# A change to a kernel

A Trainium2 kernel in raw Bass. Each change is traced through the code before it is run; then its result is given, and at the end why.

## The inputs

From the reference program:

~~~python
D_MODEL = 1024
BATCH = 1
SEQ = 256
DEPTH = 2
DEC_BATCH = 1
DEC_SEQ = 64
PAST_LEN = 512
CHUNK = 64
N_A_LAYERS = DEPTH // 2
N_B_LAYERS = DEPTH - N_A_LAYERS
N_DENSE = (DEPTH + 1) // 2
N_MOE = DEPTH // 2
GDN_HEADS = 8
GDN_DK = 128
GDN_DV = 128
GDN_QK_W = GDN_HEADS * GDN_DK
GDN_V_W = GDN_HEADS * GDN_DV
GDN_CONV_DIM = 2 * GDN_QK_W + GDN_V_W
GDN_IN_W = GDN_CONV_DIM + GDN_V_W + 2 * GDN_HEADS
CONV_W = 4
FOX_HEADS = 16
FOX_HEAD_DIM = D_MODEL // FOX_HEADS
FOX_W = FOX_HEADS * FOX_HEAD_DIM
KV_PROJ_W = 2 * FOX_W + FOX_HEADS
Q_BLOCK = 128
D_FF = 2816
N_EXPERTS = 8
TOP_K = 2
D_FF_EXPERT = 2816
NORM_EPS = 1e-6
kernel_name = "yoco_gdn_fox_stream_step"
~~~

The reference program's inputs, by name, type and shape:

~~~text
x_prompt: float32 [1, 256, 1024]
x_sample: float32 [1, 64, 1024]
c_prompt: float32 [1, 1024]
c_sample: float32 [1, 1024]
cache_k: float32 [1, 512, 16, 64]
cache_v: float32 [1, 512, 16, 64]
cache_logf: float32 [1, 512, 16]
state_delta: float32 [1, 1, 8, 128, 128]
state_conv: float32 [1, 1, 3, 3072]
ada_w: float32 [2, 1024, 6144]
ada_b: float32 [2, 6144]
pre_mix_g: float32 [2, 1024]
post_mix_g: float32 [2, 1024]
pre_ffn_g: float32 [2, 1024]
post_ffn_g: float32 [2, 1024]
gdn_w_in: float32 [1, 1024, 4112]
gdn_conv_w: float32 [1, 4, 3072]
gdn_a_log: float32 [1, 8]
gdn_dt_bias: float32 [1, 8]
gdn_o_gain: float32 [1, 128]
gdn_w_out: float32 [1, 1024, 1024]
kv_norm_g: float32 [1024]
kv_ada_w: float32 [1024, 2048]
kv_ada_b: float32 [2048]
kv_w: float32 [1024, 2064]
kv_b_f: float32 [16]
fox_w_q: float32 [1, 1024, 1024]
fox_w_o: float32 [1, 1024, 1024]
ffn_w_gate: float32 [1, 1024, 2816]
ffn_w_up: float32 [1, 1024, 2816]
ffn_w_down: float32 [1, 2816, 1024]
moe_router_w: float32 [1, 1024, 8]
moe_router_b: float32 [1, 8]
moe_w_gate: float32 [1, 8, 1024, 2816]
moe_w_up: float32 [1, 8, 1024, 2816]
moe_w_down: float32 [1, 8, 2816, 1024]
~~~

## The kernel

This version passes the check below. Parts that the changes do not touch are left out, as marked.

~~~python
import numpy as np
import concourse.bass as bass
import concourse.mybir as mybir
from concourse.alu_op_type import AluOpType as ALU
from contextlib import ExitStack
F32 = mybir.dt.float32
F32R = mybir.dt.float32r
I32 = mybir.dt.int32
U32 = mybir.dt.uint32
ACT = mybir.ActivationFunctionType
AX = mybir.AxisListType
P = 128
D = 1024
KT = D // P
TP, TS = 256, 64
T = TP + TS
# ... lines 17 to 19 left out
H, DK = 8, 128
# ... lines 21 to 24 left out
FH, FD = 16, 64
FF = 2816
FT = FF // P
NE = 8
# ... lines 29 to 43 left out
        self.sem, self.n = sem, 0
    def take(self, count):
        before = self.n
# ... lines 47 to 50 left out
        self.sem, self.n = sem, 0
# ... lines 52 to 57 left out
def hbm_inputs(nc, arrays):
    return {name: nc.dram_tensor(f"in_{name}", a.shape, F32, kind="ExternalInput").ap() for name, a in arrays.items()}
# ... lines 60 to 125 left out
    before = {first["ffn_up"] + AHEAD: ADA_EARLY, first["kv_w"] + AHEAD: ADA_EARLY + 1}
# ... lines 127 to 132 left out
class Kernel:
    def __init__(self, nc, ctx, i, o):
# ... lines 135 to 159 left out
        self.ps = [ctx.enter_context(nc.psum_tensor(f"bank{b}", [P, 512], F32)) for b in range(8)]
# ... lines 161 to 176 left out
        self.mask = self.y_flat[:, KT * T:KT * T + 2 * P]
# ... lines 178 to 182 left out
    def sb(self, name, shape, dt=F32):
        return self.ctx.enter_context(self.nc.sbuf_tensor(name, shape, dt))
    def sem(self, name):
        return self.ctx.enter_context(self.nc.semaphore(name))
# ... lines 187 to 194 left out
    def at(self, n):
        return self.place["w", n]
    def slot(self, n):
# ... lines 198 to 201 left out
    def load_next(self, sp):
# ... lines 203 to 210 left out
        else:
            for words, cols, kts, src in self.slabs[n]:
                width = sum(part[1] for part in self.slabs[n])
                sp.dma_start(self.slab_view(self.raw, p % RAW, words, cols, kts, width), src).then_inc(full, 16)
# ... lines 215 to 228 left out
    def split_hi(self, act, n):
        words = self.used(n)
        act.wait_ge(self.raw_full[self.slot(n)], self.full_count(n))
        if n >= SPL:
            act.wait_ge(self.split_read, n - SPL + 1)
        act.activation(self.halves_of(n)[0][:, 0:words], self.raw[:, self.slot(n), 0:words], ACT.Copy).then_inc(self.hi_ready, 1)
    def split_lo(self, dve, n):
        words = self.used(n)
        dve.wait_ge(self.raw_full[self.slot(n)], self.full_count(n))
        dve.wait_ge(self.hi_ready, n + 1)
        w_hi, w_lo = self.halves_of(n)
        dve.tensor_tensor(w_lo[:, 0:words], self.raw[:, self.slot(n), 0:words], w_hi[:, 0:words], ALU.subtract).then_inc(self.raw_split, 1)
# ... lines 241 to 294 left out
    def ada_act(self, act, count=1):
        for g, j, n in self.ada_unit("act", count):
            if j == ADA_GROUP:
                act.wait_ge(self.ada_read, n)
                act.activation(self.ada_rows[:], self.ada_banks(g)[0][:], ACT.Copy).then_inc(self.ada_copied, 1)
# ... lines 300 to 312 left out
    def store(self, eng, q, dst, src):
        eng.dma_start(dst, src).then_inc(self.stores[q], 16)
# ... lines 315 to 325 left out
def setup_phase(k):
    nc, i = k.nc, k.i
    x_tok = k.y_tok
    with nc.sbuf_tensor("row_squares", [P, D], F32) as row_squares, \
            nc.sbuf_tensor("rows_a", [112, P], F32) as rows_a, \
            nc.sbuf_tensor("rows_b", [89, P], F32) as rows_b, \
            nc.sbuf_tensor("conv_rows", [7, QKV_T * P], F32) as conv_rows, \
            nc.sbuf_tensor("block_masks", [P, 6, P], F32) as masks, \
            nc.sbuf_tensor("x_squares", [P, 3], F32) as ss, nc.sbuf_tensor("x_diag", [P, 3, P], F32) as diag, \
            nc.semaphore("rows_in") as rows_in, nc.semaphore("first_in") as first_in, nc.semaphore("x_root") as root, nc.semaphore("x_diag_ready") as diag_ready, \
            nc.semaphore("small_in") as small_in, nc.semaphore("const_ready") as const_ready, \
            nc.semaphore("turned") as turned, nc.semaphore("copied") as copied, \
            nc.semaphore("c_cleared") as cleared, nc.semaphore("c_ready") as cond_ready, nc.Block() as block:
# ... lines 339 to 442 left out
        def _(act):
            run = k.act_chain.on(act)
            for dst, src in conds:
                act.dma_start(dst, src).then_inc(rows_in, 16)
            for dst, src in first:
                act.dma_start(dst, src).then_inc(first_in, 16)
            for dst, src in loads:
                act.dma_start(dst, src).then_inc(small_in, 16)
            act.wait_ge(copied, 1)
            act.wait_ge(cleared, 1)
# ... lines 453 to 469 left out
        def _(dve):
            dve.memset(ss[:], 1.0)
            dve.memset(k.c_pad[:], 0.0).then_inc(cleared, 1)
# ... lines 473 to 479 left out
            def copy(n):
                ins, width, dst = turns[n]
                dve.wait_ge(turned, n + 1)
                src = k.ps[6 + n % 2][:, 0:len(ins) * width].rearrange("p (q n) -> p q n", n=width)
                dve.tensor_copy(dst, src).then_inc(copied, 1)
# ... lines 485 to 500 left out
class Renewal:
# ... lines 502 to 538 left out
    def coefs(self, dve):
        k = self.k
        k.dve_chain.on(dve)(dve.tensor_scalar(self.k_coef[:], self.scale, 1.0, None, ALU.add))
        dve.tensor_tensor(self.k_coef[:], self.k_coef[:], self.gain.unsqueeze(2).to_broadcast([P, KT, 2]), ALU.mult).then_inc(k.sig["coef"].sem, 1)
# ... lines 543 to 553 left out
    def act(self, act):
        k, sig = self.k, self.k.sig
        act.wait_ge(sig["coef"].sem, self.coef0 + 1)
        def high(kt):
# ... lines 558 to 563 left out
            act.activation(self.hi[:, kt, :], k.yT[:, kt, :], ACT.Copy).then_inc(sig["hi"].sem, 1)
# ... lines 565 to 598 left out
def add_residual(k, eng, run, tiles):
    n = tiles.stop - tiles.start
    inv = k.squares[:, 2, :].unsqueeze(1).to_broadcast([P, n, T])
    run(eng.tensor_tensor(k.yT[:, tiles, :], k.yT[:, tiles, :], inv, ALU.mult))
    return eng.tensor_tensor(k.xT[:, tiles, :], k.xT[:, tiles, :], k.yT[:, tiles, :], ALU.add)
class Halves:
    def __init__(self, k, src, hi, lo):
        self.k, self.src, self.hi, self.lo = k, src, hi, lo
# ... lines 607 to 609 left out
    def act(self, act):
        for kt in range(KT):
            act.activation(self.hi[:, kt, :], self.src[:, kt, :], ACT.Copy).then_inc(self.k.sig["hi"].sem, 1)
    def dve(self, dve):
        for kt in range(KT):
            dve.wait_ge(self.k.sig["hi"].sem, self.hi0 + kt + 1)
            dve.tensor_tensor(self.lo[:, kt, :], self.src[:, kt, :], self.hi[:, kt, :], ALU.subtract).then_inc(self.k.sig["lo"].sem, 1)
def mixed_phase(k, n0, n_slabs, n_k, x_hi, x_lo, gate, gain, sums, renewal, row_out=None, modulation=False):
# ... lines 618 to 629 left out
    with nc.Block() as block:
# ... lines 631 to 649 left out
        def _(pe):
# ... lines 651 to 664 left out
            dense_tiles(k, pe, n0, n_slabs, n_k, x_hi, x_lo, k.ps[0:6], bank_free, half_done=sig["part"].sem, last_slab=old_sums,
                        aside=begin_modulation if modulation else None)
# ... lines 667 to 670 left out
            pe.matmul(sum_bank, k.ones[:], k.squares[:, (KT - 1) % 2, :], start=False, stop=True).then_inc(sig["part"].sem, 1)
            modulate(2 if row_out is None else 1)
            pe.wait_ge(sig["crossed"].sem, crossed0 + KT)
            pe.matmul(cross_bank, k.ones[:], cross_sum, start=True, stop=True)
            pe.wait_ge(sig["grown"].sem, grown0 + KT - 1)
            pe.matmul(grown_bank, k.ones[:], grown_sum, start=True, stop=True).then_inc(sig["part"].sem, 1)
            modulate(3)
        @block.scalar
        def _(act):
            def stats(t):
                bank = k.ps[t % 6]
                if t == KT - 2:
                    act.wait_ge(sig["part"].sem, part0 + 1)
# ... lines 684 to 689 left out
                act.activation(y_sum if t == 0 else k.squares[:, t % 2, :], bank[:, 0:T], ACT.Square).then_inc(sig["squared"].sem, 1)
# ... lines 691 to 712 left out
            act.wait_ge(sig["part"].sem, part0 + 2)
            run(act.activation(r_y, sum_bank, ACT.Ln, scale=1.0 / D, bias=k.eps[:]))
            act.activation(r_y, r_y, ACT.Exp, scale=-0.5).then_inc(sig["root"].sem, 1)
            act.wait_ge(sig["crossed"].sem, crossed0 + KT + 1)
# ... lines 717 to 719 left out
        def _(dve):
            run = k.dve_chain.on(dve)
            def sum_up(t):
# ... lines 723 to 728 left out
                if t == 0:
                    dve.tensor_tensor(cross_sum, k.yT[:, t, :], k.xT[:, t, :], ALU.mult).then_inc(sig["crossed"].sem, 1)
                else:
                    dve.wait_ge(sig["crossed"].sem, crossed0 + t)
                    run(dve.tensor_tensor(cross, k.yT[:, t, :], k.xT[:, t, :], ALU.mult))
                    dve.tensor_tensor(cross_sum, cross_sum, cross, ALU.add).then_inc(sig["crossed"].sem, 1)
# ... lines 735 to 740 left out
            dve.tensor_tensor(k.coef[:], gate, gain.unsqueeze(2).to_broadcast([P, KT, 2]), ALU.mult).then_inc(sig["coef"].sem, 1)
# ... lines 742 to 758 left out
            dve.wait_ge(sig["part"].sem, part0 + 3)
# ... lines 760 to 763 left out
            dve.tensor_scalar(cross, cross, 0.0, None, ALU.max).then_inc(sig["crossed"].sem, 1)
def dense_tiles(k, pe, n0, n_slabs, n_k, x_hi, x_lo, banks, bank_free, x_ready=None, turn=None, aside=None, half_done=None, last_slab=None):
    for s in range(n_slabs):
# ... lines 767 to 775 left out
        steps = [(half, q) for half in range(2) for q in range(n_k[g])]
        if x_ready is not None and s == 0:
            steps = [(half, q) for q in range(n_k[g]) for half in range(2)]
# ... lines 779 to 797 left out
def conv_phase(k, h32, h_hi, h_lo, qkv, z_silu, last_rows, lnb, g):
# ... lines 799 to 803 left out
    with nc.sbuf_tensor("xp", [P, 4, T + 6], F32) as xp, nc.sbuf_tensor("conv_acc", [P, 2, T + 3], F32) as acc, \
            nc.semaphore("z_ready") as z_ready, \
            nc.semaphore("xp_ready") as xp_ready, nc.semaphore("xp_ctx") as xp_ctx, nc.semaphore("conv_done") as conv_done, \
            nc.semaphore("conv_step") as conv_step, nc.semaphore("silu_done") as silu_done, \
            nc.semaphore("rows_kept") as rows_kept, nc.sbuf_tensor("gate_a", [P, 2, GC], F32) as ta, \
            nc.semaphore("ba_done") as ba_done, nc.semaphore("a_ready") as a_ready, nc.semaphore("exp_ready") as exp_ready, \
# ... lines 810 to 814 left out
        def _(sp):
            for n in range(n0 + 3, n0 + n_slabs):
                if n == n0 + RAW + 1:
                    for dst, src in k.late:
                        sp.dma_start(dst, src).then_inc(k.late_in, 16)
# ... lines 820 to 849 left out
        def _(act):
# ... lines 851 to 854 left out
            def finish(s):
                act.wait_ge(k.split_read, n0 + s + 1)
                for t in (2 * s, 2 * s + 1):
                    bank = k.ps[t % 6]
                    if t < QKV_T:
# ... lines 860 to 863 left out
                        act.activation(xp[:, t % 4, TP + 6:T + 6], bank[:, TP:T], ACT.Copy).then_inc(xp_ready, 1)
                    else:
                        act.activation(z_silu[:, t - QKV_T, :], bank[:, 0:T], ACT.Silu).then_inc(z_ready, 1)
            for kt in range(KT):
                act.wait_ge(scaled, scaled0 + kt + 1)
                act.activation(h_hi[:, kt, :], h32[:, kt, :], ACT.Copy).then_inc(hi_done, 1)
# ... lines 870 to 890 left out
        def _(dve):
            def conv(t):
# ... lines 893 to 898 left out
                for tap in range(1, CONV):
                    dve.wait_ge(conv_step, 3 * t + tap)
                    ins = dve.scalar_tensor_tensor(a, x[:, tap:tap + T + 3], w[:, tap:tap + 1], a, ALU.mult, ALU.add)
# ... lines 902 to 941 left out
def unit_phase(k, qkv):
# ... lines 943 to 949 left out
    with nc.sbuf_tensor("unit_sq", [P, 4, 512], F32) as sq, nc.sbuf_tensor("unit_inv", [P, pieces, 512], F32) as inv, \
# ... lines 951 to 956 left out
        def _(act):
            act.preload_act_table_set(LOG_EXP)
            for j in range(pieces):
                act.wait_ge(summed, summed0 + j + 1)
                act.activation(inv[:, j, :], k.ps[1 + j % 4][:], ACT.Ln, bias=k.eps[:]).then_inc(logs, 1)
            for j in range(pieces):
                act.wait_ge(logs, logs0 + j + 1)
                act.activation(inv[:, j, :], inv[:, j, :], ACT.Exp, scale=-0.5).then_inc(root, 1)
# ... lines 965 to 974 left out
        def _(dve):
# ... lines 976 to 980 left out
            for j in range(pieces):
                dve.wait_ge(root, root0 + j + 1)
                x = flat[:, j * 512:(j + 1) * 512]
                dve.scalar_tensor_tensor(x, x, DK ** -0.5 if j < pieces // 2 else 1.0, inv[:, j, :], ALU.mult, ALU.mult)
            k.ada_dve(dve, 5)
LEVELS = 5
def delta_phase(k, qkv, lnb, g, oT, z_silu, hi, lo, last_rows):
    nc, i, o = k.nc, k.i, k.o
    HALF = P // 2
# ... lines 990 to 992 left out
    with ExitStack() as mem:
        def sb(name, shape):
            return mem.enter_context(nc.sbuf_tensor(name, shape, F32))
        def sem(name):
            return mem.enter_context(nc.semaphore(name))
# ... lines 998 to 1001 left out
        heads_of = (H, H, 4)
        lt, x, w, y = ([words(1536 * n + 512 * u, heads_of[u] * HALF).rearrange("p (h n) -> p h n", n=HALF) for u in range(3)]
                       for n in range(4))
        inv = [words(6144 + 1024 * c, 1024).rearrange("p (h n) -> p h n", n=P) for c in range(2)]
        l_off = [words(8192 + 512 * c, 512)[0:HALF].rearrange("p (h n) -> p h n", n=HALF) for c in range(2)]
# ... lines 1007 to 1010 left out
            "gc_sum", "nb_ready", "gcol_exp", "ug_ready", "rows_done"))
        et_exp, et_ready, eg_ready, tail_sum, tail_ready, gram_done = (sem(n) for n in (
            "et_exp", "et_ready", "eg_ready", "tail_sum", "tail_ready", "gram_done"))
        lt_done, diag_ready, at_done, y0_ready = (sem(n) for n in ("lt_done", "diag_ready", "at_done", "y0_ready"))
        v_turned, v_ready, k_turned, k_ready, x0_turned, x0_ready = (sem(n) for n in (
            "v_turned", "v_ready", "k_turned", "k_ready", "x0_turned", "x0_ready"))
        p_done, w_ready, xy_done, xy_ready = (sem(n) for n in ("p_done", "w_ready", "xy_done", "xy_ready"))
        join_done, join_ready = sem("join_done"), sem("join_ready")
        ks_done, r_ready, u_done, u_ready, s_done, s_ready, o_done = (sem(n) for n in (
            "ks_done", "r_ready", "u_done", "u_ready", "s_done", "s_ready", "o_done"))
        state_in, cleared = sem("state_in"), sem("inv_cleared")
        sig = k.sig
        squared, squared0 = sig["squared"].sem, sig["squared"].take(5)
        gated, gated0 = sig["added"].sem, sig["added"].take(5)
        summed, summed0 = sig["summed"].sem, sig["summed"].take(5)
        logs, logs0 = sig["logs"].sem, sig["logs"].take(5)
        root, root0 = sig["root"].sem, sig["root"].take(5)
        scaled, scaled0 = sig["scaled"].sem, sig["scaled"].take(5)
        hi_done, hi_done0 = sig["hi"].sem, sig["hi"].take(5)
        lo_done, lo_done0 = sig["lo"].sem, sig["lo"].take(5)
        n_out = k.first["w_out"]
# ... lines 1032 to 1034 left out
        S = 2
# ... lines 1036 to 1039 left out
        inverse = (k_tail[S][:].rearrange("p h n -> p (h n)"), v_halves[0], v_halves[1], v_tok[S][:].rearrange("p h n -> p (h n)"), halves_of[1])
        from_bank = (b[2], b[3], b[4], b[1], b[7])
        sum_bank = (b[2], b[3], b[4], b[3], b[4])
        piece_of = ((slice(0, H), slice(TP, T)), (slice(0, 4), slice(0, P)), (slice(4, 8), slice(0, P)), (slice(0, 4), slice(P, TP)),
                    (slice(4, 8), slice(P, TP)))
        def piece(t, n):
            heads, columns = piece_of[n]
            return t[:, heads, columns]
        def shaped(a, n):
            return a.rearrange("p (h n) -> p h n", h=H if n == 0 else 4)
        cols = (slice(0, P), slice(P, TP), slice(TP, T))
# ... lines 1051 to 1056 stand in the diff
            return qkv[:, H:2 * H, cols[u]]
        def v_of(u):
            return qkv[:, 2 * H:3 * H, cols[u]]
        def at_of(u):
            return qkv[:, 2 * H:3 * H, cols[u]]
        def by64(bank, nh=H):
            return bank[:, 0:nh * HALF].rearrange("p (h n) -> p h n", n=HALF)
        def by128(bank):
            return bank[:].rearrange("p (h n) -> p h n", n=P)
        def eg_of(u):
            return eg[:, 0:H * (P, P, TS)[u]].rearrange("p (h n) -> p h n", h=H)
        def et_of(u):
            return et[:, 0:heads_of[u] * (P, P, TS)[u]].rearrange("p (h n) -> p h n", h=heads_of[u])
        def part_of(h):
# ... lines 1071 to 1078 stand in the diff
        def _(sp):
            sp.dma_start(state[1][:], i["state_delta"][0, 0].rearrange("h a e -> a h e")).then_inc(state_in, 16)
            for n in range(ADA_GROUP + 2 * SPL, ADA_EARLY * ADA_GROUP):
                k.ada_load(sp, n)
            sp.wait_ge(join_done, 2)
            k.load_through(sp, k.at(n_out + 2))
            sp.wait_ge(join_done, 4)
            sp.wait_ge(xy_ready, len(steps))
            k.load_through(sp, k.at(n_out + 3))
# ... lines 1088 to 1092 left out
        def _(pe):
            def rows(u):
# ... lines 1095 to 1097 left out
                if u < S:
                    for half in range(2):
                        last = pe.matmul(b[1 + half][:], k.ones[:], ug[:, 512 * half:512 * half + 512], start=True, stop=True)
                else:
                    for part, rs in enumerate(both):
                        pe.matmul(b[2][rs, 0:256], k.ones[rs, 0:HALF], ug[rs, 256 * part:256 * part + 256], start=True, stop=False)
                    pe.matmul(b[2][:, 0:256], k.ident[:], k.neg_mask[:].unsqueeze(1).to_broadcast([P, 4, HALF]), start=False, stop=True)
                    last = pe.matmul(b[1][:], k.ones[:], ug[:, 0:512], start=True, stop=True)
                last.then_inc(rows_done, 1)
            def gram(u):
# ... lines 1108 to 1111 left out
                if u < S:
                    for h in range(H):
                        for rs in both:
                            pe.matmul(by64(b[3])[rs, h, :], key[:, h, rs], key[:, h, rs], start=True, stop=True)
                    for h in range(H):
                        pe.matmul(by64(b[4])[lower, h, :], key[:, h, lower], key[:, h, upper], start=True, stop=True)
                    for h in range(H):
                        last = pe.matmul(by128(b[5 + h // 4])[:, h % 4, :], key[:, h, :], q[:, h, :], start=True, stop=True)
                else:
                    for bank, rhs in ((b[3], key), (b[5], q)):
                        for j in range(4):
                            for part, rs in enumerate(both):
                                h = 4 * part + j
                                last = pe.matmul(by64(bank)[rs, j, :], key[:, h, :], rhs[:, h, :], start=True, stop=True)
                last.then_inc(gram_done, 1)
            def turn(u, src, banks):
                for h in range(H):
                    if u < S:
                        last = pe.transpose(by128(banks[h // 4])[:, h % 4, :], src[:, h, :], k.ident[:])
                    else:
                        rs, j = part_of(h)
                        last = pe.matmul(by128(banks[0])[rs, j, :], src[:, h, :], k.ident[:], start=True, stop=True)
# ... lines 1134 to 1141 left out
            def turn_x(u):
                pe.wait_ge(y0_ready, u + 1)
                if u:
                    pe.wait_ge(x0_ready, u)
                else:
                    pe.wait_ge(gcol_exp, 1)
                for h in range(heads_of[u]):
                    for rs in both:
                        last = pe.matmul(by64(b[7])[rs, h, :], y[u][rs, h, :], k.ident[rs, rs], start=True, stop=True)
                last.then_inc(x0_turned, 1)
            def product(j):
# ... lines 1153 to 1167 stand in the diff
                pe.wait_ge(w_ready, j + 1)
                if j >= 2:
                    pe.wait_ge(xy_ready, j - 1)
# ... lines 1171 to 1183 stand in the diff
                bank = by64((b[7], b[2])[c])
                for h in range(H):
                    last = pe.matmul(bank[upper, h, :], l_off[c][:, h, :], x[c][lower, h, :], start=True, stop=True)
                last.then_inc(join_done, 1)
            def join(c):
                pe.wait_ge(join_ready, c + 1)
                pe.wait_ge(w_ready, len(steps))
                bank = by64((b[1], b[7])[c])
                for h in range(H):
                    last = pe.matmul(bank[lower, h, :], w[c][upper, h, :], inv[c][upper, h, HALF:P], start=True, stop=True)
# ... lines 1194 to 1198 left out
            for part, rs in enumerate(both):
# ... lines 1200 to 1220 left out
            pe.wait_ge(state_in, 16)
            pe.wait_ge(x0_ready, 3)
            for h in range(H):
                rs, j = part_of(h)
                last = pe.matmul(by128(b[7])[rs, j, :], k_of(S)[:, h, :], state[1][:, h, :], start=True, stop=True)
# ... lines 1226 to 1241 left out
            pe.wait_ge(xy_ready, len(steps))
# ... lines 1243 to 1247 left out
            pe.wait_ge(cleared, 2)
            pe.wait_ge(join_ready, 3)
            per_head((b[3], b[4]), inv[0], v_tok[0]).then_inc(u_done, 1)
# ... lines 1251 to 1269 left out
            per_head((b[1], b[7]), inv[1], v_tok[1]).then_inc(u_done, 1)
# ... lines 1271 to 1282 left out
            for half in range(2):
                for h in range(4 * half, 4 * half + 4):
                    bank = by128((b[1], b[7])[half])
# ... lines 1286 to 1297 left out
        def _(dve):
            run = k.dve_chain.on(dve)
            def decays(u):
                if u:
                    dve.wait_ge(rows_done, u)
                if u < S:
                    dve.tensor_tensor(ug.rearrange("p (h n) -> p h n", h=H), k.tri_incl[:].unsqueeze(1).to_broadcast([P, H, P]),
                                      g[:, H * u:H * u + H].unsqueeze(2).to_broadcast([P, H, P]), ALU.mult).then_inc(ug_ready, 1)
# ... lines 1306 to 1332 left out
            def decayed(u):
                dve.wait_ge(gram_done, u + 1)
                dve.wait_ge((et_ready, et_exp)[u == S], u + 1)
                e = et_of(u)
                if u < S:
                    for rs in both:
                        dve.scalar_tensor_tensor(lt[u][rs, :, :], by64(b[3])[rs, :, :], -1.0, e[rs, :, rs], ALU.mult, ALU.mult)
                    dve.scalar_tensor_tensor(l_off[u], by64(b[4])[lower, :, :], -1.0, e[lower, :, upper], ALU.mult, ALU.mult).then_inc(lt_done, 1)
# ... lines 1341 to 1344 left out
                else:
                    dve.scalar_tensor_tensor(lt[u], by64(b[3], 4), -1.0, e, ALU.mult, ALU.mult).then_inc(lt_done, 1)
# ... lines 1347 to 1351 left out
            def first(u):
                dve.wait_ge(diag_ready, u + 1)
                nh = heads_of[u]
                dve.tensor_tensor(y[u], lt[u], k.masks[:, 0, :].unsqueeze(1).to_broadcast([P, nh, HALF]), ALU.mult).then_inc(y0_ready, 1)
            def keys(u):
                dve.wait_ge(k_turned, u + 1)
                dve.wait_ge(tail_ready, u + 1)
                if u < S:
                    for half in range(2):
                        hs = slice(4 * half, 4 * half + 4)
                        last = dve.tensor_tensor(k_tail[u][:, hs, :], by128(b[3 + half]),
                                                 tail[:, u, hs].unsqueeze(2).to_broadcast([P, 4, DK]), ALU.mult)
                else:
                    last = dve.tensor_tensor(k_tail[u][:], by128(b[3]), tail[:, u, 0:4].unsqueeze(2).to_broadcast([P, 4, DK]), ALU.mult)
                last.then_inc(k_ready, 1)
            def residue(u, banks):
                for h in range(heads_of[u]):
# ... lines 1369 to 1380 left out
            for u in U:
                if u < S:
                    diffs(u)
                tails(u)
                if u < S:
# ... lines 1386 to 1388 left out
                    k.ada_dve(dve, 4)
                first(u)
                keys(u)
            dve.wait_ge(gcol_exp, 1)
            run(dve.tensor_scalar(gcol[:], gcol[:], -1.0, None, ALU.mult))
            k.ada_dve(dve, 8)
            for j, (n, u) in enumerate(steps):
                dve.wait_ge(p_done, j + 1)
# ... lines 1397 to 1403 stand in the diff
                    dve.wait_ge(ks_done, 1)
                    residue(S, (b[7],))
            k.ada_dve(dve, 1)
            k.ada_dve(dve, 5)
            dve.wait_ge(s_done, 1)
            for half in range(2):
                last = dve.tensor_copy(state[0][:, 4 * half:4 * half + 4, :], by128(b[5 + half]))
            last.then_inc(s_ready, 1)
# ... lines 1412 to 1427 left out
            add_state(1, S, state[1], last_state[1])
# ... lines 1429 to 1446 left out
        def _(pool):
            for c in range(2):
                pool.memset(inv[c][upper, :, 0:HALF], 0.0).then_inc(cleared, 1)
            pool.wait_ge(cleared, 2)
# ... lines 1451 to 1466 left out
        def _(act):
            def exps(u):
# ... lines 1469 to 1473 left out
                if u < S:
                    act.wait_ge(diff_done, u + 1)
                    last = act.activation(e, e, ACT.Exp)
                else:
                    for h in range(4):
                        last = act.activation(e[:, h, :], by64(b[2])[:, h, :], ACT.Exp, bias=nb[:, 2 * H + h:2 * H + h + 1])
                last.then_inc(et_exp, 1)
                if u < S:
# ... lines 1482 to 1487 left out
                act.activation(tail[:, u, 0:heads_of[u]], tail[:, u, 0:heads_of[u]], ACT.Exp).then_inc(tail_ready, 1)
            def values(u):
                act.wait_ge(v_turned, u + 1)
                for half in range(heads_of[u] // 4):
                    last = act.activation(v_tok[u][:, 4 * half:4 * half + 4, :], by128(b[1 + half]), ACT.Copy)
                last.then_inc(v_ready, 1)
            def first(u):
                act.wait_ge(x0_turned, u + 1)
                act.activation(x[u], by64(b[7], heads_of[u]), ACT.Copy).then_inc(x0_ready, 1)
            def rows_out(u, banks):
                for half in range(heads_of[u] // 4):
                    last = act.activation(v_tok[u][:, 4 * half:4 * half + 4, :], by128(banks[half]), ACT.Copy)
# ... lines 1500 to 1506 left out
            exps(1)
            first(0)
            values(1)
            exps(2)
            first(1)
            values(2)
            first(2)
# ... lines 1514 to 1527 stand in the diff
                    for c in range(2):
                        act.wait_ge(join_done, c + 1)
                        act.activation(w[c][upper, :, :], by64((b[7], b[2])[c])[upper, :, :], ACT.Copy).then_inc(join_ready, 1)
                    k.ada_act(act, 1)
                    k.ada_act(act, 5)
                    for c in range(2):
                        act.wait_ge(join_done, c + 3)
                        act.activation(inv[c][lower, :, HALF:P], by64((b[1], b[7])[c])[lower, :, :], ACT.Copy).then_inc(join_ready, 1)
            act.wait_ge(u_done, 1)
            rows_out(S, (b[2],))
# ... lines 1538 to 1548 left out
            def high(n):
                act.wait_ge(scaled, scaled0 + n + 1)
                act.activation(piece(hi, n), piece(oT, n), ACT.Copy).then_inc(hi_done, 1)
# ... lines 1552 to 1571 left out
def copy_phase(k, n0, n_slabs, n_k, x_hi, x_lo, dst, scale=1.0, renewal=None, rows=None, caches=None, modulation=False):
# ... lines 1573 to 1576 left out
    with nc.Block() as block:
# ... lines 1578 to 1596 left out
        def _(act):
            def finish(group):
                act.wait_ge(k.split_read, n0 + (group + 1) * len(n_k))
                for t in (2 * group, 2 * group + 1):
                    act.activation(dst[:, t, :], k.ps[t % 6][:, 0:T], ACT.Copy, scale=scale).then_inc(emptied, 1)
# ... lines 1602 to 1627 left out
def ffn_up_phase(k, h_hi, h_lo, a_hi, a_lo, renewal):
    nc, n0, n_slabs = k.nc, k.first["ffn_up"], FT
    with nc.sbuf_tensor("gate_silu", [P, 2, T], F32) as gs, \
            nc.semaphore("gate_ready") as gate_ready, nc.semaphore("a_ready") as a_ready, \
            nc.semaphore("a_hi_ready") as hi_ready, nc.semaphore("a_lo_ready") as lo_ready, nc.Block() as block:
# ... lines 1633 to 1644 left out
        def _(act):
# ... lines 1646 to 1650 left out
            def high(f):
                act.wait_ge(a_ready, f + 1)
                act.activation(a_hi[:, f, :], a32[f % 2], ACT.Copy).then_inc(hi_ready, 1)
# ... lines 1654 to 1688 left out
def value_phase(k, h_hi, h_lo, h32, v_new, logf, past_logf, neg_rows, neg_far, past_k, k_past_t, caches_in, query):
# ... lines 1690 to 1692 left out
    with nc.sbuf_tensor("lf_t", [P, 3, FH], F32) as lt, \
            nc.semaphore("lf_done") as lf_done, nc.semaphore("lf_pre") as pre, nc.semaphore("lf_ln") as ln_ready, \
            nc.semaphore("lf_ready") as ready, nc.semaphore("sums_done") as sums_done, nc.semaphore("sums_kept") as sums_kept, \
# ... lines 1696 to 1714 left out
        def _(pe):
            def rows(out, tiles, j):
                n = tiles[j][1]
                for q in range(j + 1):
                    src, nk = tiles[q]
# ... lines 1720 to 1771 left out
        def _(act):
# ... lines 1773 to 1779 left out
            for s in range(n_slabs):
# ... lines 1781 to 1783 left out
                if s == 1:
# ... lines 1785 to 1787 left out
                    act.activation(lt[:], lt[:], ACT.Ln, bias=1.0).then_inc(ln_ready, 1)
# ... lines 1789 to 1827 left out
class FarBias:
    def __init__(self, space, far, first, rest):
        self.space = space.rearrange("p t (h n) -> p (t h) n", n=PAST)
        self.far = far.rearrange("(p two) n -> two p n", two=2)
        self.first, self.rest = first, rest
    def pair(self, p):
        return self.space[:, (p - 2) % FPAIRS, :]
    def load(self, sp, p0, p1, arrived):
# ... lines 1836 to 1838 left out
        for part, rs in enumerate((slice(0, FD), slice(FD, P))):
            sp.dma_start(self.space[rs, c0:c0 + p1 - p0, :],
                         self.far[part, p0:p1, :].unsqueeze(0).to_broadcast([FD, p1 - p0, PAST])).then_inc(arrived, 16)
# ... lines 1842 to 1875 left out
def attention_phase(k, qT, k_new, k_past, v_new, v_past, caches_in, neg_rows, far_bias, mask, o_hi, o_lo, slots, cleared_in, n_next):
    nc = k.nc
    with ExitStack() as mem:
        def sb(name, shape):
            return mem.enter_context(nc.sbuf_tensor(name, shape, F32))
        def sem(name):
            return mem.enter_context(nc.semaphore(name))
# ... lines 1883 to 1887 left out
        high_copied, out_copied, cleared = sem("out_hi"), sem("out_copied"), sem("cleared")
# ... lines 1889 to 1898 left out
        def _(sp):
# ... lines 1900 to 1905 left out
            sp.dma_start(slots.rearrange("(n p) d -> p n d", p=P),
                         zero[:].unsqueeze(1).to_broadcast([P, NE * SLOTS // P, D])).then_inc(cleared_in, 16)
# ... lines 1908 to 1912 left out
        def _(pe):
# ... lines 1914 to 1965 left out
            pe.wait_ge(cleared, 1)
# ... lines 1967 to 1976 left out
        def _(dve):
            run = k.dve_chain.on(dve)
            dve.memset(pt[TS:P, :, T_NEW:T_NEW + P], 0.0).then_inc(cleared, 1)
            def shift(p):
# ... lines 1981 to 1996 left out
                take(s[:, C_PAST:SCORES], past[:], far_bias.pair(p), low[:, 4:5], low[:, 4:5]).then_inc(far_freed, 1)
# ... lines 1998 to 2019 left out
        def _(act):
# ... lines 2021 to 2026 left out
            def high(p):
                act.wait_ge(mixed, p + 1)
                act.activation(o_hi[:, p, :], out_bank(p)[:, 0:T], ACT.Copy).then_inc(high_copied, 1)
            exps(0)
            exps(1)
            for p in range(FPAIRS):
# ... lines 2033 to 2039 left out
                act.activation(w[:, T_PAST:T_NEW], b[6][:], ACT.Copy).then_inc(turned_copied, 1)
# ... lines 2041 to 2048 left out
class Caches:
    def __init__(self, k, past_k, past_logf, mask, v_new, caches_in):
        self.k, self.past_k, self.past_logf, self.mask, self.v_new, self.caches_in = k, past_k, past_logf, mask, v_new, caches_in
# ... lines 2052 to 2055 left out
    def pool(self, pool):
        run, mask = self.k.pool_chain.on(pool), self.mask
# ... lines 2058 to 2063 left out
SLOTS = ROUNDS * P
def turn_after(c):
    return 4 * (c + 1) + 1 if c < CH - 1 else UP_SLABS + 1
def moe_phase(k, mem, renewal, h32, h_tok, row, w, idx_f, idx, rounds, slots, scattered_in, y_in, final, gates_ready):
    nc, i = k.nc, k.i
    n0 = k.first["moe"]
    def sb(name, shape, dt=F32):
        return mem.enter_context(nc.sbuf_tensor(name, shape, dt))
# ... lines 2072 to 2080 left out
    with ExitStack() as sems:
        def sem(name):
            return sems.enter_context(nc.semaphore(name))
# ... lines 2084 to 2090 left out
        picked, one, two, place = (sb(n, [P, 3, NE]) for n in ("picked", "one", "two", "place"))
# ... lines 2092 to 2097 left out
        side_turned, side_turned0 = k.sig["part"].sem, k.sig["part"].take(1)
        side_kept, side_kept0 = k.sig["crossed"].sem, k.sig["crossed"].take(2)
# ... lines 2100 to 2108 left out
        both = ((slice(0, 2), P), (slice(2, 3), TS))
# ... lines 2110 to 2113 left out
        G, TB, DB, Y = k.ps[0:2], k.ps[2:4], k.ps[4:6], k.ps[6:8]
# ... lines 2115 to 2131 left out
        def _(pool):
# ... lines 2133 to 2146 left out
            def fetch(e):
                pool.indirect_dma_start(xg[:, e % 2, :], None, slots[:, :], bass.IndirectOffsetOnAxis(ap=idx[:, e:e + 1], axis=0)).then_inc(
# ... lines 2149 to 2191 left out
        def _(sp):
# ... lines 2193 to 2204 left out
            def again(r):
                for g in range(ROUND_SLABS):
# ... lines 2207 to 2209 left out
                    for words, cols, kts, src in moe_parts(i, e, j):
                        sp.dma_start(k.slab_view(k.raw, slot_n, words, cols, kts, cols), src).then_inc(k.raw_full[slot_n], 16)
# ... lines 2212 to 2215 left out
        def _(pe):
# ... lines 2217 to 2288 left out
            def run_round(r):
# ... lines 2290 to 2297 left out
                for e in range(NE):
# ... lines 2299 to 2301 left out
                    for j in range(UP_SLABS):
                        c, name, k0, kts, _, n = UP[j]
                        bank = G[name == "moe_w_up"]
# ... lines 2305 to 2335 left out
                for t, (t0, nt) in enumerate(TOKEN_TILES):
                    for n in range(2):
                        c = slice(512 * n, 512 * n + 512)
                        bank = (G, TB, Y)[t][n][0:nt, :]
# ... lines 2340 to 2343 left out
                        pe.matmul(bank, last_t[:, t0:t0 + nt], out[:, LAST % 2, c], start=(t < 2), stop=True).then_inc(told, 1)
# ... lines 2345 to 2347 left out
        def _(act):
            def high(m):
# ... lines 2350 to 2352 left out
                act.activation(h_tok[0:nt, t, half * 512:(half + 1) * 512], k.ps[KEPT[m]][0:nt, :], ACT.Copy).then_inc(tok_kept, 1)
            def x_row(m):
# ... lines 2355 to 2357 left out
                act.activation(k.x_tok[0:nt, t, half * 512:(half + 1) * 512], k.ps[KEPT[m]][0:nt, :], ACT.Copy).then_inc(tok_kept, 1)
            renewal.act(act)
            act.wait_ge(logits_done, 1)
            act.activation(row_l[:], l_rows, ACT.Copy).then_inc(l_kept, 1)
# ... lines 2362 to 2369 left out
            def split(r, g):
                m = n0 + g
                act.wait_ge(k.raw_full[k.slot(m)], full_count(r, g))
# ... lines 2373 to 2587 left out
        self.sums = k.wlf[:, 1, 0:4]
# ... lines 2589 to 2596 left out
        k, sums, root = self.k, self.sums, self.k.sig["root"].sem
# ... lines 2598 to 2615 left out
        k, sums, rows = self.k, self.sums, self.rows
# ... lines 2617 to 2650 left out
def build(nc, i, o):
    ctx = ExitStack()
    with ctx:
        k = Kernel(nc, ctx, i, o)
        squares = ctx.enter_context(ExitStack())
        k.squares = squares.enter_context(nc.sbuf_tensor("squares", [P, 3, T], F32))
# ... lines 2657 to 2662 left out
        k.masks = early.enter_context(nc.sbuf_tensor("masks", [P, 6, TS], F32))
# ... lines 2664 to 2673 left out
        def parts(stack, name, tiles=KT):
            return tuple(stack.enter_context(nc.sbuf_tensor(f"{name}_{part}", [P, tiles, T], F32R)) for part in ("hi", "lo"))
        with ExitStack() as gdn:
            def sb(name, shape, dt=F32):
                return gdn.enter_context(nc.sbuf_tensor(name, shape, dt))
            with nc.sbuf_tensor("z_silu", [P, H, T], F32) as z_silu:
# ... lines 2680 to 2682 left out
            with nc.sbuf_tensor("qkv", [P, QKV_T, T], F32) as qkv:
# ... lines 2684 to 2687 left out
            with nc.sbuf_tensor("lnb", [P, GC], F32) as lnb, nc.sbuf_tensor("g", [P, GC], F32) as g:
# ... lines 2689 to 2708 left out
        with ExitStack() as s:
# ... lines 2710 to 2715 left out
            mixed_phase(k, k.first["ffn_down"], 12, [8, 8, 6], a_hi, a_lo, k.mod_tiles(0, GT_F), k.gain("post_ffn", 0),
                        s.enter_context(nc.sbuf_tensor("ffn_sums", [P, 6, T], F32)), to_kv, modulation=True)
        slots = nc.dram_tensor("slot_rows_far", (NE * SLOTS, D), F32).ap()
        with ExitStack() as s:
            def sb(name, shape, dt=F32):
                return s.enter_context(nc.sbuf_tensor(name, shape, dt))
# ... lines 2722 to 2725 left out
            mask = k.mask
# ... lines 2727 to 2752 left out
        with ExitStack() as s:
            def sb(name, shape, dt=F32):
                return s.enter_context(nc.sbuf_tensor(name, shape, dt))
# ... lines 2756 to 2771 left out
~~~

## The check

Each version is built for the chip and then run in the instruction-level simulator with its race detector on. The run must end, and the outputs must be finite and agree with the reference within bounds. A version can fail by a data race, a semaphore race, a deadlock, NaN or inf, wrong values, a read of memory that it has not written, or a refusal by the build. The simulator fills memory that was never written with NaN and refuses most reads of bytes that still belong to an earlier tile.

## Change 1, to the kernel above

~~~diff
--- before.py
+++ after.py
@@ -1051,6 +1051,24 @@
         lower, upper = slice(0, HALF), slice(HALF, P)
         both = (lower, upper)
         steps = [(n, u) for n in range(1, LEVELS + 1) for u in U]
+        far_pairs = {1: (), 2: (2, 3), 3: (0, 3), 4: (0, 1), 5: (1, 2), LEVELS + 1: ()}
+        def crossed(n, pair):
+            return pair in far_pairs[n]
+        def sides(there):
+            return [[q for q in range(4) if not there(q)], [q for q in range(4) if there(q)]]
+        def x_pairs(n):
+            return sides(lambda q: crossed(n, q)) if n > 1 else [[0, 1], [2, 3]]
+        def y_pairs(n):
+            return sides(lambda q: crossed(n, q) != crossed(n + 1, q))
+        def heads_of_pairs(u, pairs):
+            g = heads_of[u] // 4
+            return [g * q + r for q in pairs for r in range(g)]
+        def slots(bank, u, at):
+            return bank[:, at:at + heads_of[u] * HALF // 2].rearrange("p (h n) -> p h n", n=HALF)
+        def slots_by_pair(bank, u, at):
+            return slots(bank, u, at).rearrange("p (q g) n -> p q g n", q=2)
+        def of_pairs(t, pairs):
+            return t.rearrange("p (q g) n -> p q g n", q=4)[:, pairs[0]:pairs[1] + 1:pairs[1] - pairs[0], :, :]
         def q_of(u):
             return qkv[:, 0:H, cols[u]]
         def k_of(u):
@@ -1071,8 +1089,8 @@
             return both[h // 4], h % 4
         def item(n, u):
             return 3 * (n - 1) + u
-        def p_bank(j):
-            return b[1 + j % 2]
+        def p_banks(j):
+            return (b[1], b[2]) if steps[j][0] > 1 else (b[1 + j % 2],)
         def xy_banks(j):
             return (b[3], b[4]) if j % 2 == 0 else (b[5], b[6])
         @block.sync
@@ -1153,15 +1171,25 @@
                 n, u = steps[j]
                 if n > 1:
                     pe.wait_ge(xy_ready, j - 2)
+                    pe.wait_ge(w_ready, j)
                 else:
                     pe.wait_ge(x0_ready, 3)
                     pe.wait_ge(v_ready, 3)
-                if j >= 2:
-                    pe.wait_ge(w_ready, j - 1)
-                bank = by64(p_bank(j))
-                for h in range(heads_of[u]):
-                    for rs in both:
-                        last = pe.matmul(bank[rs, h, :], lt[u][rs, h, :], x[u][rs, h, :], start=True, stop=True)
+                    if j >= 2:
+                        pe.wait_ge(w_ready, j - 1)
+                if n == 1:
+                    bank = by64(p_banks(j)[0])
+                    for h in range(heads_of[u]):
+                        for rs in both:
+                            last = pe.matmul(bank[rs, h, :], lt[u][rs, h, :], x[u][rs, h, :], start=True, stop=True)
+                else:
+                    heads = [heads_of_pairs(u, pairs) for pairs in x_pairs(n)]
+                    for slot in range(heads_of[u] // 2):
+                        for far in range(2):
+                            h = heads[far][slot]
+                            for part, rs in enumerate(both):
+                                last = pe.matmul(slots(p_banks(j)[far], u, 0)[both[part ^ far], slot, :], lt[u][rs, h, :], x[u][rs, h, :],
+                                                 start=True, stop=True)
                 last.then_inc(p_done, 1)
             def update(j):
                 n, u = steps[j]
@@ -1171,13 +1199,35 @@
                 else:
                     pe.wait_ge(k_ready, 3)
                     pe.wait_ge(at_done, 3)
-                bx, by = (by64(t) for t in xy_banks(j))
-                for h in range(heads_of[u]):
-                    for rs in both:
-                        pe.matmul(bx[rs, h, :], y[u][rs, h, :], w[u][rs, h, :], start=True, stop=True)
-                for h in range(heads_of[u]):
-                    for rs in both:
-                        last = pe.matmul(by[rs, h, :], w[u][rs, h, :], y[u][rs, h, :], start=True, stop=True)
+                xs, ys = ([heads_of_pairs(u, pairs) for pairs in of(n)] for of in (x_pairs, y_pairs))
+                def new_x(side, slot):
+                    h = xs[side][slot]
+                    far = crossed(n, 4 * h // heads_of[u])
+                    for part, rs in enumerate(both):
+                        at = both[part ^ far]
+                        last = pe.matmul(slots(xy_banks(j)[side], u, 0)[rs, slot, :], y[u][at, h, :], w[u][at, h, :], start=True, stop=True)
+                    return last
+                def new_y(side, slot):
+                    h = ys[side][slot]
+                    far, then = (crossed(m, 4 * h // heads_of[u]) for m in (n, n + 1))
+                    for part in range(2):
+                        at = both[part ^ far]
+                        last = pe.matmul(slots(xy_banks(j)[side], u, 256)[both[part ^ then], slot, :], w[u][at, h, :], y[u][at, h, :],
+                                         start=True, stop=True)
+                    return last
+                for slot in range(heads_of[u] // 2):
+                    new_x(0, slot)
+                    if n > 1:
+                        new_x(1, slot)
+                    else:
+                        new_y(1, slot)
+                for slot in range(heads_of[u] // 2):
+                    last = new_y(0, slot)
+                    if n > 1:
+                        last = new_y(1, slot)
+                if n == 1:
+                    for slot in range(heads_of[u] // 2):
+                        last = new_x(1, slot)
                 last.then_inc(xy_done, 1)
             def off(c):
                 pe.wait_ge(xy_ready, item(LEVELS, c) + 1)
@@ -1397,7 +1447,13 @@
                 if j >= 3:
                     dve.wait_ge(xy_done, j - 2)
                 nh = heads_of[u]
-                dve.tensor_tensor(w[u], by64(p_bank(j), nh), k.masks[:, n, :].unsqueeze(1).to_broadcast([P, nh, HALF]), ALU.mult).then_inc(w_ready, 1)
+                if n == 1:
+                    last = dve.tensor_tensor(w[u], by64(p_banks(j)[0], nh), k.masks[:, n, :].unsqueeze(1).to_broadcast([P, nh, HALF]), ALU.mult)
+                else:
+                    mask = k.masks[:, n, :].unsqueeze(1).unsqueeze(1).to_broadcast([P, 2, nh // 4, HALF])
+                    for side, pairs in enumerate(x_pairs(n)):
+                        last = dve.tensor_tensor(of_pairs(w[u], pairs), slots_by_pair(p_banks(j)[side], u, 0), mask, ALU.mult)
+                last.then_inc(w_ready, 1)
                 k.ada_dve(dve, 1)
                 if j == 0:
                     dve.wait_ge(v_ready, 3)
@@ -1514,14 +1570,15 @@
             k.ada_act(act, 8)
             for j, (n, u) in enumerate(steps):
                 act.wait_ge(xy_done, j + 1)
-                nh = heads_of[u]
-                bx, by = (by64(t, nh) for t in xy_banks(j))
-                act.activation(x[u], bx, ACT.Copy)
-                if n == LEVELS and u < S:
-                    for rs in both:
-                        last = act.activation(inv[u][rs, :, rs], by[rs, :, :], ACT.Copy)
-                else:
-                    last = act.activation(y[u], by, ACT.Copy)
+                for side, pairs in enumerate(x_pairs(n)):
+                    act.activation(of_pairs(x[u], pairs), slots_by_pair(xy_banks(j)[side], u, 0), ACT.Copy)
+                for side, pairs in enumerate(y_pairs(n)):
+                    src = slots_by_pair(xy_banks(j)[side], u, 256)
+                    if n == LEVELS and u < S:
+                        for rs in both:
+                            last = act.activation(of_pairs(inv[u], pairs)[rs, :, :, rs], src[rs, :, :, :], ACT.Copy)
+                    else:
+                        last = act.activation(of_pairs(y[u], pairs), src, ACT.Copy)
                 last.then_inc(xy_ready, 1)
                 k.ada_act(act, 1)
                 if j == len(steps) - 1:
~~~

### Trace

1. The hunks in order.
- Hunk 1 adds helpers: `far_pairs`, `crossed`, `sides`, `x_pairs`, `y_pairs`, `heads_of_pairs`, `slots`, `slots_by_pair`, `of_pairs`.
- Hunk 2 replaces `p_bank(j)` with `p_banks(j)`: one of b1/b2 at n = 1, both at n > 1.
- Hunk 3 (`product`) adds `wait_ge(w_ready, j)` for n > 1, keeps `w_ready, j - 1` for n = 1, and crosses partition halves for far heads.
- Hunk 4 (`update`) splits X and Y over both xy banks, at columns 0 and 256.
- Hunk 5 (DVE) writes `w[u]` in two pieces for n > 1. Hunk 6 (ACT) writes `x[u]` in two pieces, and `y[u]` in two or `inv[u]` in four.

2. Pair tables by hand. `far_pairs` gives n=2 {2,3}, n=3 {0,3}, n=4 {0,1}, n=5 {1,2}, n=1 and n=6 none.
`x_pairs` ([near], [far]): n=1 [0,1],[2,3]; n=2 the same; n=3 [1,2],[0,3]; n=4 [2,3],[0,1]; n=5 [0,3],[1,2].
`y_pairs`: n=1 [0,1],[2,3]; n=2 [1,3],[0,2]; n=3 [0,2],[1,3]; n=4 [1,3],[0,2]; n=5 [0,3],[1,2]. Every side has exactly two pairs. Key 6 exists (`LEVELS + 1`), so `crossed(6, q)` finds its entry.

3. Does the slice in `of_pairs` pick the same pairs? [0,3] gives 0:4:3, pairs 0 and 3. [1,3] gives 1:4:2. [1,2] gives 1:3:1. `heads_of_pairs` for u<S has g=2: pairs [0,3] give heads 0,1,6,7, and slots 0 to 3 are read as (q=2, g=2) in that order. For S, g=1 and heads 0,3 fill two slots. The head-to-pair formula `4 * h // heads_of[u]` gives 28//8=3 for h=7, and h itself for S. Write and read agree.

4. Do slots fit the bank? u<S uses 8*64//2=256 words at 0 and at 256, ending at 512. S uses 128 words at 0 and 256..384. X and Y are disjoint and stay in one 2 KiB bank. Each read covers exactly the written slots on both halves.

5. Is the data in the half that each matmul reads? In `product`, n=3 and a head of pair 0: `lt[rs]` and `x[rs]` share rows, and output goes to `both[part ^ 1]`, so w is crossed. In `new_x`, `at = both[part ^ far]` reads y and w in the crossed half and outputs to `rs`, so X returns uncrossed. y must be crossed at n=3: `new_y` at n=2 output it to `both[part ^ then]` with then = crossed(3, 0) = True, and its own inputs were at `part ^ far` with far = False. At n=1, w and y are uncrossed and pairs 2,3 leave crossed, as n=2 needs. At n=5 then is False, so `inv[u][rs, :, rs]` receives the uncrossed Y. `off` takes `x[c][lower]`, uncrossed as before.

6. Crossing puts a block's w under the other half's mask rows. Are the mask halves equal? The masks' writer is left out. In item S the halves hold different heads (`part_of`: `both[h // 4], h % 4`), while for u<S they are the two 64-blocks; both use `k.masks[:, n, :]` for the same 64-wide recursion. Different heads need the same level mask, so the halves have to agree for the earlier version to be right.

7. PSUM reuse of b1 and b2. Items 0,1,2 use b1,b2,b1; item 2 waits `w_ready, 1`, which is item 0's read. Item 3 is the first on both banks and waits `w_ready, 3`, covering items 1 and 2. Item 7 waits 7, and item 14 waits 14. Each two-bank product follows the DVE read of its predecessor. The values copied out of b1/b2 earlier are covered by `v_ready, 3`.

8. Can the stronger wait close a cycle? `w_ready` reaches j after DVE item j-1, which needs p_done j and xy_done j-3. The product already waited `xy_ready, j - 2`, implying xy_done j-2. For j=3, DVE item 2 has no xy wait. The side `ks_done` wait is fed by matmuls printed between left-out stretches; the exact place relative to the steps loop is not shown, and its inputs need only `x0_ready, 3` and the state load. No cycle appears in printed lines.

9. xy banks: update j waits `xy_ready, j - 1`, the ACT read of item j-2 in the same pair. Items 0 and 1 are covered by `k_ready, 3` and `at_done, 3`. ACT's `last` is the final Y piece and PE's `last` the final matmul (new_y(1) for n>1, new_x(1) for n=1). The Trainium skill states that ACT is strict FIFO and matmuls complete in program order.

10. Item 14 now also uses b2, formerly only b1. `off(1)` writes b2 upper after `xy_ready, 14`, which is item 13. Does anything order it behind the DVE read of item 14? If `off(1)` is issued after `update(14)`, the line `pe.wait_ge(w_ready, j + 1)` with 15 orders it. If issued earlier, it would race. The call lines are left out. `join` carries its own `w_ready, len(steps)`. This stays the open point, not a shown fault.

11. Row tiles sharing a bank and quadrant: the Trainium skill's PSUM page warns that simultaneous writes from different row tiles collide. Near banks use row half = output half; far banks use opposite halves. For n>1, X and Y on one side have the same relation: y side 1 is precisely far != then. At n=1, bank side 1 gets `new_y` (opposite) and later `new_x` (same). Between them stand all `new_y(0)`: 8 matmuls for u<S, 4 for S, on side 0. These occupy both row halves before the switch, and completion is in order. Every group is a single start=True, stop=True, so clearing written-bits harms no sum.

12. Operand legality. `w`, mask and PSUM patterns are partition plus [2, g, 64]: three free dimensions, one PSUM input. The mask broadcast [P,2,nh//4,64] matches g=2 or 1. `of_pairs(inv[u], pairs)[rs, :, :, rs]` is [64,2,2,64], matching `src[rs]`. Matmuls from lower rows to upper outputs and the reverse already occur in `off` and `join`. Nested names do not shadow x, y or w.

13. Weighing: addresses, tables, counts and waits agree. The riskiest access is the two-bank product of item 14 against `off(1)`, closed by `update(14)`'s `w_ready, j + 1` if the hidden order is the natural one. Next comes the n=1 row-tile switch, which the intervening `new_y(0)` group separates. The version is expected to pass, with a PSUM race as the main alternative.

Verdict before the run: it passes the check (chance of passing: 84 in 100).

### Result

The version failed with a data race.

~~~text
PsumBankConflict: PSUM bank conflict (core 0): PE WRITE(bank4) and the earlier PE WRITE(bank4) both use PSUM bank 4, partitions 0-31, and nothing orders them: the earlier instruction is PE instruction #1223 and engine PE is only synchronized with PE instructions through #1191. PSUM collision: two Tensor Engine matmuls from different row tiles (stationary operands at SBUF partitions 64 and 0, tiling mode 64x64) write the same PSUM bank quadrant (partitions 0-63 and 0-63) without ordering. The PE array runs different row tiles of one tiling mode concurrently; on trn2 this is NRT error 1004 (PSUM_COLLISION) at 4 or more fp32 columns per matmul and silently wrong sums at 1-2 columns.
Prior Instruction I-2552 :  PE Matmult out=[dt.float32@bank4_set+448:[[512, 64], [1, 64]]] in=[dt.float32@raw_set+791488:[[12288, 64], [1, 64]], dt.float32@raw_set+789952:[[12288, 64], [1, 64]]] start_tensor_calc=True stop_tensor_calc=True tile_size=(64, 64) tile_position=(64, 0) 
Current Instruction I-2561 :  PE Matmult out=[dt.float32@bank4_set:[[512, 64], [1, 64]]] in=[dt.float32@raw_set+3328:[[12288, 64], [1, 64]], dt.float32@raw_set+4864:[[12288, 64], [1, 64]]] start_tensor_calc=True stop_tensor_calc=True tile_size=(64, 64) tile_position=(0, 0) 
~~~

## Trying a fix

The message names two PE writes to bank 4, partitions 0-63: the prior at column 448 from SBUF partition 64, the current at column 0 from partition 0. In `update(0)`, bank 4 is side 1 of `xy_banks`. At n = 1, `new_y(1, 3)` writes column 256 + 3*64 = 448 crossed; `new_x(1, 0)` writes column 0 uncrossed. Between them stand only the eight `new_y(0)` matmuls. Step 11 took them for a separation, but queue order does not order different row tiles. The change's late `new_x(1, slot)` loop lacks a wait. A repair that keeps this layout and order must supply completion of the crossed Y group before that loop, in items 0, 1 and 2. At n > 1 both groups of a side share their row tiles. PE can count on `x0_turned`, which stands at 3 with its printed waits over.

~~~diff
--- before.py
+++ after.py
@@ -1221,5 +1221,7 @@
                         new_x(1, slot)
                     else:
-                        new_y(1, slot)
+                        far_y = new_y(1, slot)
+                if n == 1:
+                    far_y.then_inc(x0_turned, 1)
                 for slot in range(heads_of[u] // 2):
                     last = new_y(0, slot)
@@ -1227,4 +1229,5 @@
                         last = new_y(1, slot)
                 if n == 1:
+                    pe.wait_ge(x0_turned, j + 4)
                     for slot in range(heads_of[u] // 2):
                         last = new_x(1, slot)
~~~

Items 0, 1 and 2 raise `x0_turned` to 4, 5 and 6, and each waits for `j + 4` before its uncrossed X writes. The increment precedes its wait on PE, so no cycle arises. ACT's waits for 1 to 3 end before `x0_ready` reaches 3, which the products await. A left-out user of the count is unlikely. The larger risk is a hidden second fault: `off(1)` on bank 2 against item 14, if it is issued before `update(14)`. Chance of passing: 83 in 100.

The patched version passed the check.

The pass confirms that waiting for the crossed Y group clears the reported conflict; it was not run on a chip. The patch cures the fault and keeps the change's layout, giving up only a possible overlap of each item's late X writes with the crossed writes. The forecast's `off(1)` fault was a guess at left-out lines, as was calling another user of `x0_turned` unlikely; the check reported neither.

## Why change 1 failed

Different row tiles may not write one PSUM bank quadrant at the same time, and software must order them: the message and the Trainium skill's PSUM page both say so. Disjoint columns do not help. Before the change, `update` kept X and Y in separate banks and wrote each output half `rs` from the same row half, so no quadrant changed its row tile inside an item.

On a chip an actual overlap gives error 1004 at 64 columns. Whether these two overlap with eight matmuls between them is not run, so harm in this schedule is unclear.

The trace in hindsight. Step 11 found the exact place, "At n=1, bank side 1 gets `new_y` (opposite) and later `new_x` (same)", and then closed the question with "completion is in order".

In-order completion says when the earlier matmul ends relative to the later one's end. It does not say that it ends before the later one starts, and the message says that different row tiles of one tiling mode run concurrently. Looking in `update` for a semaphore between the two groups would have shown none: its only increment was `last.then_inc(xy_done, 1)` at the end.

Step 13 repeated the error: it says that the waits agree and that the intervening `new_y(0)` group separates the switch, and no wait did. The regrouping for n > 1 in step 11 holds, and so do the pair tables of step 2 and the column sums of step 4.

To carry over. When a change makes matmuls cross partition halves, list for each PSUM bank quadrant the row tile of every writer. Wherever it switches within one tiling mode, require a wait or an explicit drain that puts the earlier matmul's completion before the later one; a wait may do so directly or through another engine that waited for it, as `xy_ready` does between items; other matmuls in between and in-order completion do not order the two.
